# Two attention layers, a mixed SSD/MLA layer and a gated feed-forward

A Trainium2 kernel in Tile, and a series of changes to it. Each change is traced through the code, then its result is given.

The kernel keeps activations transposed, with 128 channels on the partitions and up to 1024 tokens along the free dimension, and it splits fp32 operands into high and low F32R parts so that `mm3` multiplies them in three TensorE passes. `layer` runs twice, `mix` runs the SSD and latent-attention heads, and a closing block runs 22 gated feed-forward features in pairs. TensorE writes PSUM tiles, ScalarE and VectorE evacuate, split and normalise them, and DMAs on the sync queue stream weights and residuals. Many SBUF tiles come from pool `L` by tag, each tag with a fixed number of slots, and the normalised input of each token half sits in `HT`. The dependences recorded between tile accesses order the engines, and a slot is reused once all accesses to its earlier tile are done.

## The inputs

The reference program's inputs, by name, type and shape:

~~~text
x: float32 [1, 1024, 1024]
c: float32 [1, 1024]
w_ada: float32 [2, 1024, 3072]
b_ada: float32 [2, 3072]
norm_g: float32 [2, 1024]
w_in: float32 [2, 1024, 3600]
conv_w: float32 [2, 4, 1024]
w_gk: float32 [2, 16, 256]
b_gk: float32 [2, 256]
gla_norm_g: float32 [2, 128]
qn_g: float32 [2, 64]
kn_g: float32 [2, 64]
lam_q1: float32 [2, 64]
lam_k1: float32 [2, 64]
lam_q2: float32 [2, 64]
lam_k2: float32 [2, 64]
diff_norm_g: float32 [2, 128]
w_out: float32 [2, 1024, 1024]
positions_2: int32 [1, 1024]
norm_mix_pre_2: float32 [1, 1024]
norm_mix_post_2: float32 [1, 1024]
norm_ffn_pre_2: float32 [1, 1024]
norm_ffn_post_2: float32 [1, 1024]
w_in_2: float32 [1, 1024, 2212]
mla_q_norm_2: float32 [1, 256]
mla_w_q_up_2: float32 [1, 256, 768]
mla_kv_norm_2: float32 [1, 128]
mla_w_kv_up_2: float32 [1, 128, 1024]
sc_conv_w_2: float32 [1, 3, 256]
ssd_conv_w_2: float32 [1, 4, 768]
ssd_conv_b_2: float32 [1, 768]
ssd_dt_bias_2: float32 [1, 4]
ssd_a_log_2: float32 [1, 4]
ssd_d_2: float32 [1, 4]
ssd_norm_2: float32 [1, 256]
w_out_2: float32 [1, 1024, 1024]
ffn_w_up_2: float32 [1, 1024, 5632]
ffn_conv_w_2: float32 [1, 3, 5632]
ffn_conv_b_2: float32 [1, 5632]
ffn_w_down_2: float32 [1, 2816, 1024]
~~~

## The kernel

This version passes the check below. Parts that the changes do not touch are left out, as marked.

~~~python
import math
from contextlib import ExitStack
import numpy as np
import concourse.bass as bass
import concourse.tile as tile
from concourse import mybir
from concourse.masks import make_identity
F32 = mybir.dt.float32
F32R = mybir.dt.float32r
BF16 = mybir.dt.bfloat16
I32 = mybir.dt.int32
AF = mybir.ActivationFunctionType
ALU = mybir.AluOpType
AX = mybir.AxisListType
PSUM = bass.MemoryType.PSUM
DRAM = bass.MemoryType.DRAM
P = 128
D = 1024
S = 1024
KT = D // P
HALF = 512
NF = 22
WR = 2
EPS = 1e-6
NEG = -1.0e30
MAGIC = float(0x5F3759DF)
PI_SAFE = 3.1415925
def _vec_index():
    off, idx = 0, {}
    def put(name, n):
        nonlocal off
        idx[name] = off
        off += n
# ... lines 34 to 60 left out
VIDX, NVEC = _vec_index()
def build(ctx, tc, io, out, upto=99, dbg=None):
    nc = tc.nc
    V, A, T, G = nc.vector, nc.scalar, nc.tensor, nc.gpsimd
    const = ctx.enter_context(tc.tile_pool(name="const", bufs=1))
    wpool = ctx.enter_context(tc.tile_pool(name="wpool", bufs=2))
    small = ctx.enter_context(tc.tile_pool(name="small", bufs=4))
    dpool = ctx.enter_context(tc.tile_pool(name="dpool", bufs=1, space=DRAM))
    vec = const.tile([P, NVEC], F32, name="vec")
    nc.sync.dma_start(vec, io["vec"])
    def col(name, i=0, p0=0, p1=P):
        j = VIDX[name] + i
        return vec[p0:p1, j:j + 1]
    def col_block(name):
        return vec[:, VIDX[name]:VIDX[name] + KT]
    ident = const.tile([P, P], F32, name="ident")
    make_identity(nc, ident)
    ident_b = const.tile([P, P], BF16, name="ident_b")
    V.tensor_copy(ident_b, ident)
    ones_d = const.tile([P, P], F32, name="ones_d")
    G.memset(ones_d, 1.0 / D)
    ones_h = const.tile([P, P], F32, name="ones_h")
    G.memset(ones_h, 1.0 / 128)
    bones = const.tile([P, P], F32R, name="bones")
# ... lines 85 to 87 left out
    sel = const.tile([P, 4, P], F32, name="sel")
    for j in range(4):
        V.tensor_copy(sel[:, j, :].rearrange("p (g c) -> p g c", c=32), ident[:, 32 * j:32 * j + 32].unsqueeze(1).to_broadcast([P, 4, 32]))
    half = const.tile([P, P], BF16, name="half")
    G.memset(half, 0.0)
    G.memset(half[0:64, 64:128], NEG)
    tri = const.tile([P, P], BF16, name="tri")
    G.memset(tri, 0.0)
    G.affine_select(out=tri, in_=tri, compare_op=ALU.is_ge, fill=NEG, base=0, pattern=[[-1, P]], channel_multiplier=1)
    trit = const.tile([P, P], BF16, name="trit")
    G.memset(trit, 0.0)
    G.affine_select(out=trit, in_=trit, compare_op=ALU.is_ge, fill=NEG, base=0, pattern=[[1, P]], channel_multiplier=-1)
    def rows(shape=(P, S), dt=F32):
        return dpool.tile(list(shape), dt)
    def transpose(dst, src):
        n = src.shape[0]
        T.transpose(dst, src, ident[:n, :n])
    def load_w(src, kt, m=P, pool=None, tag="w", bufs=3, tiles=None):
        hi, lo = tiles or ((pool or wpool).tile([P, kt, m], F32R, tag=tag + e, name="w" + e, bufs=bufs) for e in "hl")
        n = kt * m
        fh, fl = (t.rearrange("p k m -> p (k m)") for t in (hi, lo))
        for a in range(0, n, HALF):
            b = min(n, a + HALF)
            raw = wpool.tile([P, HALF], F32, tag="wr", name="wr", bufs=WR)[:, :b - a]
            nc.sync.dma_start(raw, src[:, a:b])
            with tc.high_priority(offset=150):
                A.activation(fh[:, a:b], raw, AF.Copy)
                V.tensor_tensor(fl[:, a:b], raw, fh[:, a:b].bitcast(F32), ALU.subtract)
        return hi, lo
    def mm3(ps, w, r, start, stop):
        (wh, wl), (rh, rl) = w, r
        T.matmul(ps, wh, rh, start=start, stop=False)
        T.matmul(ps, wh, rl, start=False, stop=False)
        T.matmul(ps, wl, rh, start=False, stop=stop)
    def split(hi, lo, src):
        A.activation(hi, src, AF.Copy)
        V.tensor_tensor(lo, src, hi.bitcast(F32), ALU.subtract)
    def rstd_y(pss, dsts, y, eps=None):
        b = pss[0].shape[1] // 32
        n = b * len(pss)
        x, t = (small.tile([P, 64], F32, tag=f"nw{i}", name=f"nw{i}", bufs=2)[:, :n] for i in range(2))
        for i, (ps, d) in enumerate(zip(pss, dsts)):
            V.transpose(out=d, in_=ps)
            v = d.rearrange("p (b c) -> p b c", c=32)[:, :, 0]
            if eps is None:
                V.tensor_scalar(x[:, i * b:(i + 1) * b], v, EPS, None, ALU.add)
            else:
                V.tensor_tensor(x[:, i * b:(i + 1) * b], v, eps[:, i * b:(i + 1) * b], ALU.add)
        V.tensor_scalar(y.bitcast(I32), x.bitcast(I32), -0.5, MAGIC, ALU.mult, ALU.add)
        for _ in range(3):
            V.tensor_tensor(t, y, y, ALU.mult)
            V.scalar_tensor_tensor(t, x, -0.5, t, ALU.mult, ALU.mult)
            V.scalar_tensor_tensor(y, t, 1.5, y, ALU.add, ALU.mult)
    def spread(dst, y):
        V.transpose(out=dst, in_=y.unsqueeze(2).to_broadcast([P, y.shape[1], 32]))
    def rstd(pss, dsts, eps=None):
        b = pss[0].shape[1] // 32
        y = small.tile([P, 64], F32, tag="nw2", name="nw2", bufs=2)[:, :b * len(pss)]
        rstd_y(pss, dsts, y, eps)
        for i, d in enumerate(dsts):
            spread(d, y[:, i * b:(i + 1) * b])
    def softmax_rows(bank, dst, nk, passes, mask, sums):
        scs = []
        mx = small.tile([P, 2], F32, tag="mx", name="mx")
        for i, n0 in enumerate(range(0, nk, HALF)):
            n1 = min(nk, n0 + HALF)
            last = n1 == nk
            sc = bank()
            for e, (lw, r) in enumerate(passes):
                T.matmul(sc[:, :n1 - n0], lw, r[:, n0:n1], start=e == 0, stop=e == len(passes) - 1 and not last)
            if last:
                T.matmul(sc[:, n1 - n0 - P:n1 - n0], mask[0], mask[1], start=False, stop=True)
            V.tensor_reduce(mx[:, i:i + 1], sc[:, :n1 - n0], axis=AX.X, op=ALU.max, negate=True)
            scs.append((sc, n0, n1))
        nb = mx[:, 0:1]
        if len(scs) == 2:
            V.tensor_tensor(nb, nb, mx[:, 1:2], ALU.min)
        for i, (sc, n0, n1) in enumerate(scs):
            A.activation(dst[:, n0:n1], sc[:, :n1 - n0], AF.Exp, bias=nb, accum_out=sums[:, i:i + 1])
    def hsl(hf):
        return slice(hf * HALF, (hf + 1) * HALF)
    HT, hpool = [], []
    for hf in range(2):
        hpool.insert(0, ExitStack())
        hp = hpool[0].enter_context(tc.tile_pool(name=f"H{hf}", bufs=1, side="right"))
        HT.insert(0, [hp.tile([P, KT, HALF], F32R, name=f"H{e}{hf}") for e in "hl"])
    def hk(k, c0, c1):
        hf, o = divmod(c0, HALF)
        return tuple(t[:, k, o:o + c1 - c0] for t in HT[hf])
    def gemm_cols(ps, w, c0, c1, m=P):
        hi, lo = w
        for k in range(KT):
            mm3(ps, (hi[:, k, :m], lo[:, k, :m]), hk(k, c0, c1), k == 0, k == KT - 1)
    class Ns:
        pass
    g = Ns()
    def norm_split(t, xm, k, c0, c1, r, gcol, shift=None):
        V.scalar_tensor_tensor(t, xm, gcol(k), r, ALU.mult, ALU.mult)
        hi, lo = hk(k, c0, c1)
        if shift is None:
            split(hi, lo, t)
        else:
            A.activation(hi, t, AF.Identity, bias=shift(k))
            V.scalar_tensor_tensor(lo, t, shift(k), hi.bitcast(F32), ALU.add, ALU.subtract)
    mods = [[const.tile([P, KT], F32, name=f"mod{l}{p}") for p in range(3)] for l in range(2)]
    g1s = [const.tile([P, KT], F32, name=f"g1_{l}") for l in range(2)]
    PRE = (2, 4, 5)
    pre = {}
    pres = ExitStack()
    with ExitStack() as es:
        prep = pres.enter_context(tc.tile_pool(name="prep", bufs=1, space=PSUM, reuse_waits="tile"))
        pool = es.enter_context(tc.tile_pool(name="init", bufs=1))
        xt = [pool.tile([P, S], F32, name=f"x{k}") for k in range(KT)]
        crow = pool.tile([P, D], F32, name="crow")
# ... lines 202 to 204 left out
        t = pool.tile([P, S], F32, tag="sq0", name="sq0", bufs=2)
        A.activation(t, crow, AF.Tanh, scale=0.5)
        V.scalar_tensor_tensor(crow, t, 1.0, crow, ALU.add, ALU.mult)
        for j in PRE:
            pre[j] = [prep.tile([P, HALF], F32, name=f"pre{j}{hf}") for hf in range(2)]
        pss = pre[PRE[-1]]
        for k in range(KT):
            t = pool.tile([P, S], F32, tag="sq0", name="sq0", bufs=2)
# ... lines 213 to 215 left out
        rs = [pool.tile([P, HALF], F32, name=f"rs{hf}") for hf in range(2)]
# ... lines 217 to 219 left out
        for k in range(KT):
            acs = []
            for part in range(2):
                wt = pool.tile([P, D], F32, tag="adw", name="adw", bufs=4)
                nc.sync.dma_start(wt, io["w_ada0"][part, k])
                ac = small.tile([P, 1], F32, tag="ac", name="ac")
# ... lines 226 to 233 left out
            for hf in range(2):
                t = pool.tile([P, HALF], F32, tag="nt", name="nt", bufs=2)
# ... lines 236 to 239 left out
    od = dpool.tile([KT, P, S], F32, name="od")
    mixers, mixps = ExitStack(), ExitStack()
    L = mixers.enter_context(tc.tile_pool(name="L", bufs=1, reuse_waits="tile"))
    def wk(dt=F32, shape=(P, S)):
        return L.tile(list(shape), dt, tag="w", name="w", bufs=9)
    def sh(dt=F32, shape=(P, HALF)):
        return L.tile(list(shape), dt, tag="s", name="s", bufs=8)
    def big(tag, dt=F32, shape=(P, S)):
        return L.tile(list(shape), dt, tag=tag, name=tag, bufs={"w": 9, "p": 4, "ev": 2, "z": 2, "ah": 2, "al": 2}.get(tag, 1))
    def long():
        return big("al", F32, (P, HALF))
# ... lines 251 to 256 left out
    pm = mixps.enter_context(tc.tile_pool(name="pm", bufs=1, space=PSUM, reuse_waits="tile"))
    pc = mixps.enter_context(tc.tile_pool(name="pc", bufs=3, space=PSUM, reuse_waits="tile"))
    pt = mixps.enter_context(tc.tile_pool(name="pt", bufs=2, space=PSUM, reuse_waits="tile"))
    px = mixps.enter_context(tc.tile_pool(name="px", bufs=1, space=PSUM, reuse_waits="tile"))
    g.one_mm = False
    turns = {}
    def turn(name, n):
        turns[name] = (turns.get(name, -1) + 1) % n
        return turns[name]
    def mm_tile():
        return pm.tile([P, HALF], F32, tag="mb" if not g.one_mm and turn("mm", 2) else "ma", name="mm")
    def sc_tile():
        if g.one_mm and turn("sc", 4) == 3:
            return pm.tile([P, HALF], F32, tag="mb", name="sc")
        return pc.tile([P, HALF], F32, tag="sc", name="sc")
    def proj_steps(src, dst):
        w = load_w(src, KT)
        for hf in range(2):
            ps = mm_tile()
            gemm_cols(ps, w, hf * HALF, (hf + 1) * HALF)
            A.activation(dst[:, hsl(hf)], ps, AF.Copy)
            yield
    def proj(src, dst):
        for _ in proj_steps(src, dst):
            pass
    def tokens(dst, src, scale=1.0):
        for q in range(2):
            ps = pt.tile([P, 4, P], F32, tag="tp", name="tp")
            for i in range(4):
                transpose(ps[:, i, :], src[:, (4 * q + i) * P:(4 * q + i + 1) * P])
            A.activation(dst[:, 4 * q:4 * q + 4, :], ps, AF.Copy, scale=scale)
    def silu2(z):
        for hf in range(2):
            t, zh = sh(), z[:, hsl(hf)]
            A.activation(t, zh, AF.Tanh, scale=0.5)
            V.scalar_tensor_tensor(zh, t, 1.0, zh, ALU.add, ALU.mult)
    def token_cols(v, n):
        ps = px.tile([P, 4] + list(n), F32, tag="ax", name="tc")
        for j in range(4):
            T.matmul(ps[:, j], sel[:, j, :], v, start=True, stop=True)
        return ps
    def group_rstd(srcs, ones, c0=0, c1=S, eps=None, scale=1.0):
        pss, rs = [], []
        for src in srcs:
            for a in range(c0, c1, HALF):
                n = min(HALF, c1 - a)
                ps = pt.tile([P, HALF], F32, tag="tp", name="ms")[:, :n]
# ... lines 304 to 320 left out
    def headnorm(os_, ones, gcol, zs, dsts, c0=0, c1=S, direct=False, eps=None):
        if eps is not None:
            e = small.tile([P, 32], F32, tag="ec", name="ec", bufs=2)[:, :(c1 - c0) // 32]
# ... lines 324 to 336 left out
    def load_o(k, c0, c1):
        raw = sh()[:, :c1 - c0]
        nc.sync.dma_start(raw, od[k][:, c0:c1])
        split(*hk(k, c0, c1), raw)
    def sumsq(acc, src, first):
        if first:
            A.activation(acc, src, AF.Square)
        else:
            t = sh()[:, :acc.shape[1]]
            A.activation(t, src, AF.Square)
            V.tensor_tensor(acc, acc, t, ALU.add)
    def col_mean(acc):
        ps = px.tile([P, HALF], F32, tag="ax", name="nps")[:, :acc.shape[1]]
        T.matmul(ps, ones_d, acc, start=True, stop=True)
        return ps
    def slabs(tiles, n):
        return [t[:, a:a + n] for t in tiles for a in range(0, S, n)][:KT]
    cact2 = big("x4")
# ... lines 355 to 357 left out
    def ada_later(layer):
        if not later or layer == 0 and later[0][:2] == (1, 2):
            return
        l, part, k = later.pop(0)
        ac = small.tile([P, 2], F32, tag="ac2", name="ac")
        for i in range(2):
            wt = sh()
            nc.sync.dma_start(wt, io["w_ada1"][3 * l + part - 2, k, i])
            V.scalar_tensor_tensor(wt, wt, 0.5, cact2[:, hsl(i)], ALU.mult, ALU.mult, accum_out=ac[:, i:i + 1])
        b = VIDX[f"b_ada{l}"] + part * KT + k
        V.scalar_tensor_tensor(mods[l][part][:, k:k + 1], ac[:, 0:1], vec[:, b:b + 1], ac[:, 1:2], ALU.add, ALU.add)
    def layer(l, xsrc, xdst):
        lam_init = 0.8 - 0.6 * math.exp(-0.3 * l)
        win = io["w_in"][l]
        def conv_silu(j, ci):
            u = preu.pop(j, None) if l == 0 else None
            if u is None:
                u = big("p")
                proj(win[j], u)
            acc = wk()
            cw = lambda tap: col(f"conv{l}", tap * 8 + ci)
            A.activation(acc, u, AF.Copy, scale=cw(3))
            for s in (1, 2, 3):
                V.scalar_tensor_tensor(acc[:, s:], u[:, :S - s], cw(3 - s), acc[:, s:], ALU.mult, ALU.add)
            silu2(acc)
            ada_later(l)
            ada_later(l)
            return acc
        lv = VIDX[f"lam{l}"]
        lp = small.tile([64, 2], F32, tag="lp", name="lp", bufs=1)
        V.tensor_tensor(lp[:, 0:1], vec[0:64, lv:lv + 1], vec[0:64, lv + 1:lv + 2], ALU.mult)
        V.tensor_tensor(lp[:, 1:2], vec[0:64, lv + 2:lv + 3], vec[0:64, lv + 3:lv + 4], ALU.mult)
        lps = px.tile([P, 2], F32, tag="ax", name="ax")
        T.matmul(lps, ones_d[0:64], lp, start=True, stop=True)
        le = small.tile([P, 2], F32, tag="le", name="le", bufs=1)
        A.activation(le, lps, AF.Exp, scale=float(D))
        nlam = const.tile([P, 1], F32, name=f"nlam{l}")
        V.scalar_tensor_tensor(nlam, le[:, 1:2], -lam_init, le[:, 0:1], ALU.add, ALU.subtract)
        dg = const.tile([P, 1], F32, name=f"dg{l}")
        V.tensor_scalar(dg, col(f"diff_g{l}"), 0.5 * (1.0 - lam_init), None, ALU.mult)
        qg = const.tile([P, 1], F32, name=f"qg{l}")
        V.tensor_scalar(qg, col(f"qn{l}"), 0.125, None, ALU.mult)
        kg = col(f"kn{l}")
        gg = const.tile([P, 1], F32, name=f"gg{l}")
        V.tensor_scalar(gg, col(f"gla_g{l}"), 0.5, None, ALU.mult)
        graw = wpool.tile([P, KT, 16], F32, tag="wr", name="wr", bufs=WR)
# ... lines 404 to 416 left out
        GQ, GK, GV, GZ, DQ, DK, DV, DZ = 0, 2, 4, 8, 12, 16, 20, 24
        def gla_pair(p):
            mn = wk()
            ab = wk()
            for hf in range(2):
                ps = px.tile([P, HALF], F32, tag="ax", name="ax")
# ... lines 423 to 434 left out
            a = L.tile([P, 16], F32, tag="ga", name="ga", bufs=2)
# ... lines 436 to 450 left out
            for t in range(8):
                for c in range(2):
                    n = 2 * t + c
                    rs = slice(64 * c, 64 * c + 64)
                    ups = px.tile([P, 2, P], F32, tag="ax", name="ax")
# ... lines 456 to 467 left out
            for qt in range(4):
# ... lines 469 to 474 left out
                ops = px.tile([P, 4, 2, 64], F32, tag="ax", name="ax")
# ... lines 476 to 487 left out
        def diff_prep(h):
            res = Ns()
            res.eps = small.tile([P, 8], F32, tag="el", name="el", bufs=2)
# ... lines 491 to 515 left out
            for hf in range(2):
# ... lines 517 to 519 left out
                ps = pt.tile([P, 4, P], F32, tag="tp", name="tp")
# ... lines 521 to 524 left out
        def diff_attn(r, o, sb):
            attn = []
            for i in (2 * sb, 2 * sb + 1):
                nk = (i + 1) * P
                ls = small.tile([P, 2, 2], F32, tag="ls", name="ls")
# ... lines 530 to 538 left out
                cf = small.tile([P, 1], F32, tag="cf", name="cf")
# ... lines 540 to 543 left out
            pv = pv_tile()
            def mm(kb, c0, ah, al, start, stop):
                mm3(pv[:, c0:], (r.vh[:, kb, :], r.vl[:, kb, :]), (ah, al), start, stop)
            weighted(attn, sb, mm)
            A.activation(o[:, sb * 256:(sb + 1) * 256], pv, AF.Copy)
            ada_later(l)
        def out_part(c0, c1, xs):
# ... lines 551 to 558 left out
            for m in range(KT):
                xo = big("ah", F32, (P, HALF))[:, :n]
                nc.sync.dma_start(xo, xsrc[m][:, c0:c1])
                V.tensor_tensor(xs[m], xs[m], xo, ALU.add)
                nc.sync.dma_start(xdst[m][:, c0:c1], xs[m])
                sumsq(acc, xs[m], m == 0)
            r = long()[:, :n]
            rstd([col_mean(acc)], [r])
            for k in range(KT):
                if l == 0:
                    norm_split(sh()[:, :n], xs[k], k, c0, c1, r, lambda k: g1s[1][:, k:k + 1], lambda k: mods[1][0][:, k:k + 1])
                else:
                    norm_split(sh()[:, :n], xs[k], k, c0, c1, r, lambda k: col("mix_pre", k))
        gla_pair(0)
        gla_pair(1)
        for h in range(4):
            r = diff_prep(h)
            o = wk()
            if h < 3:
                for sb in range(4):
                    diff_attn(r, o, sb)
            else:
                diff_attn(r, o, 0)
                diff_attn(r, o, 1)
# ... lines 583 to 585 left out
            if h < 3:
                headnorm([o], ones_h, dg, [z], [4 + h], eps=r.eps)
        if l == 0:
            V.scalar_tensor_tensor(g1s[1], mods[1][1], 1.0, col_block("norm_g1"), ALU.add, ALU.mult)
        def operand(c0, c1):
            for k in range(7):
                load_o(k, c0, c1)
            headnorm([o], ones_h, dg, [z], [7], c0, c1, True, r.eps)
        operand(0, HALF)
        diff_attn(r, o, 2)
        diff_attn(r, o, 3)
        operand(HALF, S)
        out_part(0, HALF, slabs([big("ev"), big("ev"), wk(), wk()], HALF))
        out_part(HALF, S, slabs([wk() for _ in range(4)], HALF))
    def pv_tile():
        if turn("pv", 2) == 0:
            g.pv = px.tile([P, HALF], F32, tag="ax", name="pv")
        i = turns["pv"]
        return g.pv[:, 256 * i:256 * i + 256]
    def weighted(attn, sb, mm):
        last = 2 * sb
        for k0 in range(0, last + 2, 2):
            ah = big("ah", F32R, (P, 4, P))
            al = big("al", F32R, (P, 4, P))
            tp = pt.tile([P, 4, P], F32, tag="tp", name="tp")
            for kb in range(2):
                for e in range(2):
                    if k0 < last or e >= kb:
                        transpose(tp[:, 2 * kb + e, :], attn[e][:, (k0 + kb) * P:(k0 + kb + 1) * P])
            for c0, c1 in ((0, 4),) if k0 < last else ((0, 2), (3, 4)):
                split(ah[:, c0:c1], al[:, c0:c1], tp[:, c0:c1])
            for kb in range(2):
                c0 = P if k0 == last and kb else 0
                h, lo = (t.rearrange("p c q -> p (c q)")[:, 256 * kb + c0:256 * kb + 256] for t in (ah, al))
                mm(k0 + kb, c0, h, lo, k0 + kb == 0, k0 + kb == last + 1)
    xd = dpool.tile([KT, P, S], F32, name="xd0")
    xd1 = dpool.tile([KT, P, S], F32, name="xd1")
    xd2 = dpool.tile([KT, P, S], F32, name="xd2")
    yff = [const.tile([P, 16], F32, name=f"yff{i}") for i in range(2)]
    layer(0, io["xT"], xd)
    layer(1, xd, xd1)
    FIRST = (0, NF, 1, NF + 1)
    first = {}
    def mix():
        SSD, SC, CQ, CKV, KR = 0, 8, 14, 16, 17
        win = io["w_in2"]
        qd = dpool.tile([8, 96, S], F32, name="qd")
        kd = dpool.tile([8, 64, S], F32, name="kd")
        krd = dpool.tile([32, S], F32, name="krd")
        vd = dpool.tile([8, P, 8, 64], F32, name="vd")
        kr = big("vl")
        proj(win[KR], kr)
        cos, sin = ([big(t, F32, (P, HALF)) for _ in range(2)] for t in ("ah", "al"))
        c1 = float(np.float32(6.28125))
        c2 = float(np.float32(2.0 * math.pi - c1))
        c2 = float(np.float32(int(c2 * 2**22) / 2**22))
        c3 = float(2.0 * math.pi - c1 - c2)
        for hf in range(2):
            pi_, ang, kq = sh(I32), sh(), sh()
            nc.sync.dma_start(pi_, io["pos"][0:1, hsl(hf)].to_broadcast([P, HALF]))
            V.tensor_copy(ang, pi_)
            V.tensor_scalar(ang, ang, col("inv_freq"), None, ALU.mult)
            V.tensor_scalar(kq, ang, 1.0 / (2.0 * math.pi), 12582912.0, ALU.mult, ALU.add)
            V.tensor_scalar(kq, kq, -12582912.0, None, ALU.add)
            for cc in (c1, c2, c3):
                V.scalar_tensor_tensor(ang, kq, -cc, ang, ALU.mult, ALU.add)
# ... lines 652 to 656 left out
        def latent(j, n, ones, gain, scale):
            us = []
            for i in range(n):
                u = big("ev")
                proj(win[j + i], u)
                us.append(u)
            res = [(wk(F32R), wk(F32R)) for _ in us]
            for hf, r in enumerate(group_rstd([us], ones, scale=scale)):
                for i, u in enumerate(us):
                    uh = u[:, hsl(hf)]
                    V.scalar_tensor_tensor(uh, uh, gain[:, i:i + 1], r, ALU.mult, ALU.mult)
                    split(res[i][0][:, hsl(hf)], res[i][1][:, hsl(hf)], uh)
            return res
        def up(ps, w, k0, lat, hf):
            for k, (hi, lo) in enumerate(lat):
                mm3(ps, (w[0][:, k0 + k, :], w[1][:, k0 + k, :]), (hi[:, hsl(hf)], lo[:, hsl(hf)]), k == 0, k == len(lat) - 1)
        def up_tile():
            return sc_tile() if turn("up", 5) > 1 else mm_tile()
        def load_up(nm, tag):
            return load_w(io[nm], 8, tiles=[big(tag, F32R, (P, 8, P)) for _ in range(2)])
        qgain = small.tile([P, 2], F32, tag="qg", name="qg", bufs=1)
# ... lines 678 to 683 left out
        for hf in range(2):
# ... lines 685 to 687 left out
            V.tensor_tensor(t[64:96], t[64:96], u[64:96], ALU.add)
            nc.sync.dma_start(krd[:, hsl(hf)], t[64:96])
        for t in range(8):
            ps, e = up_tile(), sh()
            a, b = (c[:, t * P:(t + 1) * P] for c in ckv[0])
            vh, vl = (w[:, 4:8, :].rearrange("p k m -> p (k m)") for w in wkv)
            T.matmul(ps, a, vh, start=True, stop=False)
            T.matmul(ps, a, vl, start=False, stop=False)
            T.matmul(ps, b, vh, start=False, stop=True)
            A.activation(e, ps, AF.Copy)
            nc.sync.dma_start(vd[:, :, t, :].rearrange("h p c -> p h c"), e.rearrange("p (h c) -> p h c", h=8))
        for w, lat, dst in ((wkv, ckv, kd), (wqn, cq, qd)):
            for p in range(4):
                for hf in range(2):
                    ps, t = up_tile(), sh()
                    up(ps, w, p * len(lat), lat, hf)
                    A.activation(t, ps, AF.Copy)
                    nc.sync.dma_start(dst[2 * p:2 * p + 2, 0:64, hsl(hf)], t)
        for quad in range(2):
            for hf in range(2):
# ... lines 708 to 712 left out
                V.tensor_tensor(t, t, u, ALU.add)
                nc.sync.dma_start(qd[4 * quad:4 * quad + 4, 64:96, hsl(hf)], t)
        dt, ab, u1 = (big("p", F32, (4, S)) for _ in range(3))
        dtb = col("dt_bias", 0, 0, 4)
        A.activation(ab, kr[0:4], AF.Abs, bias=dtb)
        A.activation(ab, ab, AF.Exp, scale=-1.0)
        V.tensor_scalar(u1, ab, 1.0, None, ALU.add)
        V.scalar_tensor_tensor(ab, u1, -1.0, ab, ALU.add, ALU.subtract, reverse1=True)
        A.activation(u1, u1, AF.Ln)
        V.tensor_tensor(u1, u1, ab, ALU.add)
        V.tensor_scalar(dt, kr[0:4], dtb, 0.0, ALU.add, ALU.max)
        V.tensor_tensor(dt, dt, u1, ALU.add)
        ea = small.tile([4, 1], F32, tag="ea", name="ea", bufs=1)
        A.activation(ea, col("a_log", 0, 0, 4), AF.Exp)
        V.tensor_scalar(ab, dt, ea, -1.0, ALU.mult, ALU.mult)
        acs = big("vh", F32, (4, S))
        smask = sh(BF16, (4, S))
        G.memset(smask, 1.0)
        G.memset(smask.rearrange("p (c t) -> p c t", t=P)[:, :, 0], 0.0)
        V.tensor_tensor_scan(acs, smask, ab, 0.0, ALU.mult, ALU.add)
        acs2 = big("vl", F32R, (P, S))
        G.memset(acs2.bitcast(F32), 0.0)
        A.activation(acs2[0:4], acs, AF.Copy)
        V.tensor_tensor(acs2[32:36], acs, acs2[0:4].bitcast(F32), ALU.subtract)
        pick = small.tile([P, 4], F32R, tag="pick", name="pick", bufs=1)
        V.tensor_tensor(pick, ident[:, 0:4], ident[:, 32:36], ALU.add)
        dps = pt.tile([P, 2, 8, 4], F32, tag="tp", name="dps")
        for c in range(8):
            transpose(dps[:, 0, c, :], dt[:, c * P:(c + 1) * P])
            transpose(dps[:, 1, c, :], acs[:, c * P:(c + 1) * P])
        dtc, nacs, aend, wend, dec = (L.tile([P, 8, 4], F32, name=f"dt{i}") for i in range(5))
        V.tensor_copy(dtc, dps[:, 0])
        V.tensor_scalar(nacs, dps[:, 1], -1.0, None, ALU.mult)
        def acs_rows(ps, h, hf, mask):
            T.matmul(ps, pick[:, h:h + 1].to_broadcast([P, P]), acs2[:, hsl(hf)], start=True, stop=not mask)
            if mask:
                T.matmul(ps, ident_b, trit.unsqueeze(1).to_broadcast([P, 4, P]), start=False, stop=True)
        def conv_silu(ci):
            u = big("ev")
            proj(win[SSD + 2 + ci], u)
            acc = wk()
            cw = lambda tap: col("ssd_conv", tap * 6 + ci)
            A.activation(acc, u, AF.Identity, scale=cw(3), bias=col("ssd_conv_b", ci))
            for s_ in (1, 2, 3):
                V.scalar_tensor_tensor(acc[:, s_:], u[:, :S - s_], cw(3 - s_), acc[:, s_:], ALU.mult, ALU.add)
            for hf in range(2):
                t, ah = sh(), acc[:, hsl(hf)]
                A.activation(t, ah, AF.Tanh, scale=0.5)
                V.tensor_scalar(t, t, 0.5, 0.5, ALU.mult, ALU.add)
                V.tensor_tensor(ah, ah, t, ALU.mult)
            return acc
        mts = big("x4", F32, (P, 8, P))
        imt = 0
        ys = []
        for gi in range(2):
            xs = conv_silu(gi)
            Bm = conv_silu(2 + gi)
            Cm = conv_silu(4 + gi)
            xt_ = wk(shape=(P, 8, P))
            bt = wk(shape=(P, 8, P))
            tokens(xt_, xs)
            tokens(bt, Bm)
            dcs = []
            E = big("p")
            for j in range(2):
                h = 2 * gi + j
                dc = wk(shape=(P, 8, P))
                for hf in range(2):
                    ps = px.tile([P, 4, P], F32, tag="ax", name="ax")
                    acs_rows(ps, h, hf, False)
                    V.tensor_copy(aend[:, 4 * hf:4 * hf + 4, h], ps[:, :, P - 1])
                    js = slice(64 * j, 64 * j + 64)
                    A.activation(E[js, hsl(hf)], ps[js].rearrange("p c t -> p (c t)"), AF.Exp)
                    ps2 = px.tile([P, 4, P], F32, tag="ax", name="ax")
                    acs_rows(ps2, h, hf, True)
                    for c in range(4):
                        A.activation(dc[:, 4 * hf + c, :], ps2[:, c, :], AF.Exp, bias=nacs[:, 4 * hf + c, h:h + 1])
# ... lines 790 to 800 left out
            for c in range(7):
                st = px.tile([P, P], F32, tag="ax", name="ax")
# ... lines 803 to 810 left out
            for hf in range(2):
                yo = pt.tile([P, 4, P], F32, tag="tp", name="yo")
# ... lines 813 to 823 left out
                yd = pc.tile([P, 4, P], F32, tag="sc", name="yd")
                for c in range(4):
                    cc = 4 * hf + c
                    gp = px.tile([P, P], F32, tag="ax", name="ax")
# ... lines 828 to 862 left out
        def head(h):
            r = Ns()
            r.j = h % 2
            if r.j == 0:
                g.rl = small.tile([P, 2, 8, 2], F32, tag="rl", name="rl", bufs=2)
# ... lines 868 to 885 left out
        def mla(r, o, sb):
# ... lines 887 to 894 left out
            pv = pv_tile()
            def mm(kb, c0, ah, al, start, stop):
                T.matmul(pv[:, c0:], r.v[:, kb, :], ah, start=start, stop=False)
                T.matmul(pv[:, c0:], r.v[:, kb, :], al, start=False, stop=stop)
# ... lines 899 to 902 left out
        def scaled(o, rl, c0, c1):
            b0, n = c0 // P, (c1 - c0) // P
            l = small.tile([P, 2, 8], F32, tag="lc", name="lc", bufs=2)[:, :, :n]
# ... lines 906 to 908 left out
            y = small.tile([P, 32], F32, tag="yl", name="yl", bufs=2)[:, :4 * n]
# ... lines 910 to 943 left out
        def operand(c0, c1, o):
            for k in (0, 1, 4, 5, 6, 7):
                load_o(k, c0, c1)
            split(*hk(3, c0, c1), next(scaled(o, r0.rl, c0, c1))[1])
        def take(steps, n=1):
            for _ in range(n):
                next(steps, None)
# ... lines 951 to 985 left out
    with ExitStack() as es:
        pm = es.enter_context(tc.tile_pool(name="Fpm", bufs=4, space=PSUM, reuse_waits="tile"))
        pd = es.enter_context(tc.tile_pool(name="Fpd", bufs=3, space=PSUM, reuse_waits="tile"))
        px = es.enter_context(tc.tile_pool(name="Fpx", bufs=1, space=PSUM, reuse_waits="tile"))
        u_tile = wk
        def cv_tile():
            return big("ev" if turn("cv", 3) else "x4")
        pre2 = {j: u_tile() for j in FIRST}
# ... lines 994 to 997 left out
        def up_half(w, u, hf):
            ps = pm.tile([P, HALF], F32, tag="mm", name="mm")
            gemm_cols(ps, w, hf * HALF, (hf + 1) * HALF)
            V.tensor_tensor(u[:, hsl(hf)], ps, rff[:, hsl(hf)], ALU.mult)
        def conv(j, u, c0, c1):
            acc = cv_tile()[:, :c1 - c0]
            cw = lambda tap: col("ffn_conv", tap * 2 * NF + j)
            A.activation(acc, u[:, c0:c1], AF.Identity, scale=cw(2), bias=col("ffn_conv_b", j))
            for s_ in (1, 2):
                o = s_ if c0 == 0 else 0
                V.scalar_tensor_tensor(acc[:, o:], u[:, c0 + o - s_:c1 - s_], cw(2 - s_), acc[:, o:], ALU.mult, ALU.add)
            return acc
        def g_tiles():
            tile_ = (lambda dt: big("z", dt)) if turn("g", 3) == 2 else wk
            return tile_(F32R), tile_(F32R)
        def gated(f, ug, uu, gh, gl, c0, c1):
            ga = conv(f, ug, c0, c1)
            ua = conv(NF + f, uu, c0, c1)
            A.activation(ga, ga, AF.Silu)
            V.tensor_tensor(ga, ga, ua, ALU.mult)
            split(gh[:, c0:c1], gl[:, c0:c1], ga)
        def load_d(f):
            return load_w(io["w_down"][f], 1, D, tiles=[big("p", F32R, (P, 1, D)) for _ in range(2)])
        ya = {}
        def yat(m, c0, c1):
            hf, o = divmod(c0, HALF)
            if (m, hf) not in ya:
                if m < 6:
                    ya[m, hf] = sh() if m < 4 else big(("ah", "al")[m - 4], F32, (P, HALF))
                else:
                    y = big(("vh", "vl")[m - 6])
                    ya[m, 0], ya[m, 1] = y[:, hsl(0)], y[:, hsl(1)]
            return ya[m, hf][:, o:o + c1 - c0]
        def down(gs, m, c0, c1, first):
            n = c1 - c0
            ps = pd.tile([P, HALF], F32, tag="dn", name="dn")[:, :n]
            for i, (gh, gl, w) in enumerate(gs):
                ms = slice(m * P, (m + 1) * P)
                mm3(ps, (w[0][:, 0, ms], w[1][:, 0, ms]), (gh[:, c0:c1], gl[:, c0:c1]), i == 0, i == 1)
            y = yat(m, c0, c1)
            if first:
                V.tensor_copy(y, ps)
            else:
                V.tensor_tensor(y, ps, y, ALU.add)
        for hf in range(2):
            for j in FIRST:
                up_half(ws[j], pre2[j], hf)
        def up_tile(j):
            u = pre2.pop(j, None)
            if u is None:
                w = load_w(io["w_up"][j], KT)
                u = u_tile()
                for hf in range(2):
                    up_half(w, u, hf)
            return u
        for f0 in range(0, NF - 2, 2):
            gs = []
            for f in (f0, f0 + 1):
                ug = up_tile(f)
                uu = up_tile(NF + f)
                gh, gl = g_tiles()
                gated(f, ug, uu, gh, gl, 0, S)
                gs.append((gh, gl))
            gs = [(gh, gl, load_d(f0 + i)) for i, (gh, gl) in enumerate(gs)]
            for m in range(KT):
                for hf in range(2):
                    down(gs, m, hf * HALF, (hf + 1) * HALF, f0 == 0)
        last = (NF - 2, NF - 1)
        us = {j: u_tile() for f in last for j in (f, NF + f)}
        gs = [g_tiles() for f in last]
        sqt = [t.bitcast(F32) for t in g_tiles()]
        xo = {}
        def ups(hf):
            for i, f in enumerate(last):
                for j in (f, NF + f):
                    up_half(load_w(io["w_up"][j], KT), us[j], hf)
                gated(f, us[f], us[NF + f], gs[i][0], gs[i][1], hf * HALF, (hf + 1) * HALF)
        def downs(c0, c1, on_pe):
            n = c1 - c0
            ps = px.tile([P, HALF], F32, tag="ax", name="nps")[:, :n]
            if not on_pe:
                acc = cv_tile()[:, :n]
            for m in range(KT):
                down(gs, m, c0, c1, False)
                y = yat(m, c0, c1)
                t = sqt[m % 2][:, hsl(m // 2 % 2)][:, :n]
                A.activation(acc if m == 0 and not on_pe else t, y, AF.Square)
                if on_pe:
                    T.matmul(ps, ones_d, t, start=m == 0, stop=m == KT - 1)
                elif m:
                    V.tensor_tensor(acc, acc, t, ALU.add)
            if not on_pe:
                T.matmul(ps, ones_d, acc, start=True, stop=True)
            return ps
        def scale_of(ps):
            r = cv_tile()[:, :ps.shape[1]]
            rstd([ps], [r])
            return r
        def finish(c0, c1, r):
            for m in range(KT):
                y = yat(m, c0, c1)
                V.scalar_tensor_tensor(y, y, col("ffn_post", m), r, ALU.mult, ALU.mult)
                V.tensor_tensor(y, y, xo[m, c0 // HALF][:, c0 % HALF:c0 % HALF + c1 - c0], ALU.add)
                nc.sync.dma_start(out[m][:, c0:c1], y)
        ups(0)
        gs = [gs[i] + (load_d(f),) for i, f in enumerate(last)]
        hpool[0].close()
        xp = es.enter_context(tc.tile_pool(name="X", bufs=1, side="right", reuse_waits="tile"))
        for h in range(2):
            xt = xp.tile([P, KT, HALF], F32, name=f"xo{h}")
            for m in range(KT):
                xo[m, h] = xt[:, m, :]
                nc.sync.dma_start(xo[m, h], xd2[m][:, hsl(h)])
        ups(1)
        ps = downs(0, HALF, False)
        r1 = scale_of(ps)
        ps = downs(HALF, HALF + 256, True)
        r2 = scale_of(ps)
        ps3 = downs(HALF + 256, S, True)
        finish(0, HALF, r1)
        finish(HALF, HALF + 256, r2)
        finish(HALF + 256, S, scale_of(ps3))
    hpool[1].close()
    mixers.close()
    if dbg is not None:
        src = {1: xd, 2: xd1, 25: xd2}.get(upto, od)
        for k in range(KT):
            nc.sync.dma_start(dbg[k], src[k])
def _cols(w, cols, kt):
    m = w[:, cols]
    return np.ascontiguousarray(m.reshape(kt, P, -1).transpose(1, 0, 2).reshape(P, -1))
def _chan(v):
    return np.asarray(v).reshape(-1, P).T
def _rep(v):
    v = np.asarray(v).reshape(-1)
    return np.tile(v, P // v.size)[:, None]
def _pad(v, p0=0):
    r = np.zeros((P, 1), np.float32)
    v = np.asarray(v).reshape(-1)
    r[p0:p0 + v.size, 0] = v
    return r
def layout(inputs):
# ... lines 1140 to 1142 left out
    def put(name, arr):
        vec[:, VIDX[name]:VIDX[name] + arr.shape[1]] = arr
    put("c", _chan(i["c"]))
    for l in range(2):
# ... lines 1147 to 1206 left out
def kernel(**inputs):
    import concourse.bacc as bacc
    from concourse.bass_utils import run_bass_kernel_spmd
    arrays = {f"in_{k}_dram": v for k, v in layout(inputs).items()}
    nc = bacc.Bacc("TRN2", target_bir_lowering=False, num_devices=1)
    io = {k[3:-5]: nc.dram_tensor(k, v.shape, mybir.dt.from_np(v.dtype), kind="ExternalInput").ap() for k, v in arrays.items()}
    out = nc.dram_tensor("out_0_dram", (KT, P, S), F32, kind="ExternalOutput").ap()
    with tile.TileContext(nc) as tc, ExitStack() as ctx:
        build(ctx, tc, io, out)
    r = run_bass_kernel_spmd(nc, [arrays], core_ids=[0])
    return np.ascontiguousarray(np.asarray(r.results[0]["out_0_dram"]).reshape(D, S).T).reshape(1, S, D)
~~~

## The check

Each version is built for the chip and then run in the instruction-level simulator with its race detector on. The run must end, and the outputs must be finite and agree with the reference within bounds. A version can fail by a data race (a PSUM bank conflict among them), a semaphore race, a deadlock, NaN or inf, wrong values, a read of memory that it has not written, or a refusal by the build. The simulator fills memory that was never written with NaN and refuses most reads of bytes that still belong to an earlier tile. Tile gives a tile its slot at its first write; tiles of one tag take their slots in the order in which the code first writes them, while other ready work may be reordered; a deadlock over slots is found when the kernel is built.

## Change 1, to the kernel above

This one passes the check and is taken as given; a later change starts from it.

~~~diff
--- before.py
+++ after.py
@@ -1093,8 +1093,8 @@
             r = cv_tile()[:, :ps.shape[1]]
             rstd([ps], [r])
             return r
-        def finish(c0, c1, r):
-            for m in range(KT):
+        def finish(c0, c1, r, ms=range(KT)):
+            for m in ms:
                 y = yat(m, c0, c1)
                 V.scalar_tensor_tensor(y, y, col("ffn_post", m), r, ALU.mult, ALU.mult)
                 V.tensor_tensor(y, y, xo[m, c0 // HALF][:, c0 % HALF:c0 % HALF + c1 - c0], ALU.add)
~~~

## Change 2, on top of change 1

~~~diff
--- before.py
+++ after.py
@@ -608,15 +608,14 @@
             ah = big("ah", F32R, (P, 4, P))
             al = big("al", F32R, (P, 4, P))
             tp = pt.tile([P, 4, P], F32, tag="tp", name="tp")
+            bs = [(kb, e) for kb in range(2) for e in range(2) if k0 < last or e >= kb]
+            for c, (kb, e) in enumerate(bs):
+                transpose(tp[:, c, :], attn[e][:, (k0 + kb) * P:(k0 + kb + 1) * P])
+            n = len(bs)
+            split(ah[:, :n], al[:, :n], tp[:, :n])
             for kb in range(2):
-                for e in range(2):
-                    if k0 < last or e >= kb:
-                        transpose(tp[:, 2 * kb + e, :], attn[e][:, (k0 + kb) * P:(k0 + kb + 1) * P])
-            for c0, c1 in ((0, 4),) if k0 < last else ((0, 2), (3, 4)):
-                split(ah[:, c0:c1], al[:, c0:c1], tp[:, c0:c1])
-            for kb in range(2):
-                c0 = P if k0 == last and kb else 0
-                h, lo = (t.rearrange("p c q -> p (c q)")[:, 256 * kb + c0:256 * kb + 256] for t in (ah, al))
+                c0 = P if n == 3 and kb else 0
+                h, lo = (t.rearrange("p c q -> p (c q)")[:, 256 * kb:256 * kb + 256 - c0] for t in (ah, al))
                 mm(k0 + kb, c0, h, lo, k0 + kb == 0, k0 + kb == last + 1)
     xd = dpool.tile([KT, P, S], F32, name="xd0")
     xd1 = dpool.tile([KT, P, S], F32, name="xd1")
@@ -1050,27 +1049,33 @@
                 for hf in range(2):
                     up_half(w, u, hf)
             return u
-        for f0 in range(0, NF - 2, 2):
+        def pair_down(gs, f0, hfs):
+            for hf in hfs:
+                for m in range(KT):
+                    down(gs, m, hf * HALF, (hf + 1) * HALF, f0 == 0)
+        def pair(f0, tiles):
             gs = []
             for f in (f0, f0 + 1):
                 ug = up_tile(f)
                 uu = up_tile(NF + f)
-                gh, gl = g_tiles()
+                gh, gl = tiles()
                 gated(f, ug, uu, gh, gl, 0, S)
                 gs.append((gh, gl))
-            gs = [(gh, gl, load_d(f0 + i)) for i, (gh, gl) in enumerate(gs)]
-            for m in range(KT):
-                for hf in range(2):
-                    down(gs, m, hf * HALF, (hf + 1) * HALF, f0 == 0)
+            return [(gh, gl, load_d(f0 + i)) for i, (gh, gl) in enumerate(gs)]
+        for f0 in range(0, NF - 4, 2):
+            pair_down(pair(f0, g_tiles), f0, range(2))
+        ahead = iter([[wk(F32R), wk(F32R)], [big("z", F32R), big("z", F32R)]])
+        before = pair(NF - 4, lambda: next(ahead))
         last = (NF - 2, NF - 1)
         us = {j: u_tile() for f in last for j in (f, NF + f)}
-        gs = [g_tiles() for f in last]
-        sqt = [t.bitcast(F32) for t in g_tiles()]
+        sqt = [u_tile() for _ in range(2)]
         xo = {}
         def ups(hf):
-            for i, f in enumerate(last):
+            for f in last:
                 for j in (f, NF + f):
                     up_half(load_w(io["w_up"][j], KT), us[j], hf)
+        def gates(hf):
+            for i, f in enumerate(last):
                 gated(f, us[f], us[NF + f], gs[i][0], gs[i][1], hf * HALF, (hf + 1) * HALF)
         def downs(c0, c1, on_pe):
             n = c1 - c0
@@ -1100,21 +1105,30 @@
                 V.tensor_tensor(y, y, xo[m, c0 // HALF][:, c0 % HALF:c0 % HALF + c1 - c0], ALU.add)
                 nc.sync.dma_start(out[m][:, c0:c1], y)
         ups(0)
-        gs = [gs[i] + (load_d(f),) for i, f in enumerate(last)]
         hpool[0].close()
         xp = es.enter_context(tc.tile_pool(name="X", bufs=1, side="right", reuse_waits="tile"))
-        for h in range(2):
-            xt = xp.tile([P, KT, HALF], F32, name=f"xo{h}")
-            for m in range(KT):
-                xo[m, h] = xt[:, m, :]
-                nc.sync.dma_start(xo[m, h], xd2[m][:, hsl(h)])
-        ups(1)
+        gs = [[xp.tile([P, S], F32R, name=f"g{e}{i}") for e in "hl"] for i in range(2)]
+        gates(0)
+        gs = [(*gs[i], load_d(f)) for i, f in enumerate(last)]
+        xt = xp.tile([P, KT, HALF], F32, name="xo0")
+        for m in range(KT):
+            xo[m, 0] = xt[:, m, :]
+            nc.sync.dma_start(xo[m, 0], xd2[m][:, hsl(0)])
+        pair_down(before, NF - 4, (0,))
         ps = downs(0, HALF, False)
         r1 = scale_of(ps)
+        finish(0, HALF, r1)
+        ups(1)
+        gates(1)
+        for m in range(0, KT, 2):
+            t = u_tile()
+            for i in range(2):
+                xo[m + i, 1] = t[:, hsl(i)]
+                nc.sync.dma_start(xo[m + i, 1], xd2[m + i][:, hsl(1)])
+        pair_down(before, NF - 4, (1,))
         ps = downs(HALF, HALF + 256, True)
         r2 = scale_of(ps)
         ps3 = downs(HALF + 256, S, True)
-        finish(0, HALF, r1)
         finish(HALF, HALF + 256, r2)
         finish(HALF + 256, S, scale_of(ps3))
     hpool[1].close()
~~~

The change packs the transposed blocks in `weighted` and reorders the feed-forward tail, so that the first half finishes before `ups(1)`. Two things are to be checked: whether the `p` slots for the last `load_d` calls come free without waiting on matmuls queued behind `downs(0, HALF, False)`, and whether the diagonal `mm` for `kb` 1 reads the block its transpose filled.

`load_d` takes two `p` tiles per feature, and `p` has four slots. `before = pair(NF - 4, lambda: next(ahead))` loads features 18 and 19, so its weights hold all four. Their last readers are the matmuls of `pair_down(before, NF - 4, (1,))`, far below. The `load_d(f)` calls for features 20 and 21 ask for four more.

Each `down` first writes a `dn` tile, and one tag's tiles are first written in code order. The eight of `downs(0, HALF, False)` precede those of the `(1,)` call, and the first of them needs `w[0]` of feature 20. So `A.activation(fh[:, a:b], raw, AF.Copy)` for feature 20 waits for a `p` slot, that slot waits for the `(1,)` matmuls, these wait behind the `dn` tiles of `downs`, and `downs` waits for that activation. Feature 20's two raw pieces hold both `wr` slots, so feature 21's first load waits as well.

On the diagonal `attn[1]` for `kb` 1 lands in block 2, and the slice 256:384 reads block 2, so that place holds. The circle over `p` remains, and the build cannot schedule it.

Verdict: it deadlocks.

Result: the version deadlocked.

~~~text
DeadlockException: Deadlock detected!
Tile wr_21247 (needed by I-21248, InstDMACopy from kernel.py::112) is waiting for a slot of tag 'wr' (without tag= or offset=, a tile's tag is its name) of pool 'wpool' (bufs=2); all of that tag's slots are held by wr_21237, wr_21241.
Tile p_21235 (needed by I-21239, InstActivation from kernel.py::114) is waiting for a slot of tag 'p' (without tag= or offset=, a tile's tag is its name) of pool 'L' (bufs=4); all of that tag's slots are held by p_21033, p_21034, p_21043, p_21044.
If the tiles on a line above must be live at the same time, raise bufs= for their tag or give some of them another tag.
  line 1228, in kernel: with tile.TileContext(nc) as tc, ExitStack() as ctx:
~~~

## Change 3, to the kernel above

~~~diff
--- before.py
+++ after.py
@@ -608,15 +608,14 @@
             ah = big("ah", F32R, (P, 4, P))
             al = big("al", F32R, (P, 4, P))
             tp = pt.tile([P, 4, P], F32, tag="tp", name="tp")
+            bs = [(kb, e) for kb in range(2) for e in range(2) if k0 < last or e >= kb]
+            for c, (kb, e) in enumerate(bs):
+                transpose(tp[:, c, :], attn[e][:, (k0 + kb) * P:(k0 + kb + 1) * P])
+            n = len(bs)
+            split(ah[:, :n], al[:, :n], tp[:, :n])
             for kb in range(2):
-                for e in range(2):
-                    if k0 < last or e >= kb:
-                        transpose(tp[:, 2 * kb + e, :], attn[e][:, (k0 + kb) * P:(k0 + kb + 1) * P])
-            for c0, c1 in ((0, 4),) if k0 < last else ((0, 2), (3, 4)):
-                split(ah[:, c0:c1], al[:, c0:c1], tp[:, c0:c1])
-            for kb in range(2):
-                c0 = P if k0 == last and kb else 0
-                h, lo = (t.rearrange("p c q -> p (c q)")[:, 256 * kb + c0:256 * kb + 256] for t in (ah, al))
+                c0 = P if n == 3 and kb else 0
+                h, lo = (t.rearrange("p c q -> p (c q)")[:, 256 * kb:256 * kb + 256 - c0] for t in (ah, al))
                 mm(k0 + kb, c0, h, lo, k0 + kb == 0, k0 + kb == last + 1)
     xd = dpool.tile([KT, P, S], F32, name="xd0")
     xd1 = dpool.tile([KT, P, S], F32, name="xd1")
~~~

The change writes the needed transposes in `weighted` to consecutive blocks of `tp` and splits them with one call. Two things are to be checked: whether the slice of `ah` and `al` for `kb` 1 on the diagonal holds the block of `attn[1]` that `pv[:, c0:]` needs, and whether `split` and `mm` read only blocks written in that iteration.

On the diagonal, where `k0 == last`, the test `e >= kb` leaves `bs` as (0, 0), (0, 1), (1, 1). `n` is 3, and `attn[1]` for `kb` 1 is transposed into block 2 of `tp`. For that `kb`, `c0` is 128 and the slice `256 * kb:256 * kb + 256 - c0` is 256:384, exactly block 2. Its 128 columns match `pv[:, c0:]`, the second query block, which belongs to `attn[1]`. Off the diagonal `bs` has four entries in the order `2 * kb + e`, `c0` is 0, and the slices are 0:256 and 256:512.

The transposes fill blocks 0 to `n - 1` of `tp`. `split` reads `tp[:, :n]` and writes `ah[:, :n]` and `al[:, :n]`, which is 384 columns on the diagonal and 512 elsewhere. The two `mm` calls read 0:256 and 256:384, or all 512, so block 3 is untouched on the diagonal. The data dependences run transposes, ScalarE copy, VectorE subtract, matmul. The matmul with `start` covers all 256 columns of `pv`, so the 128-wide diagonal step adds onto sums already there.

Verdict: it passes the check.

Result: the version passed the check.

## Change 4, on top of change 3

~~~diff
--- before.py
+++ after.py
@@ -1049,27 +1049,33 @@
                 for hf in range(2):
                     up_half(w, u, hf)
             return u
-        for f0 in range(0, NF - 2, 2):
+        def pair_down(gs, f0, hfs):
+            for hf in hfs:
+                for m in range(KT):
+                    down(gs, m, hf * HALF, (hf + 1) * HALF, f0 == 0)
+        def pair(f0, tiles):
             gs = []
             for f in (f0, f0 + 1):
                 ug = up_tile(f)
                 uu = up_tile(NF + f)
-                gh, gl = g_tiles()
+                gh, gl = tiles()
                 gated(f, ug, uu, gh, gl, 0, S)
                 gs.append((gh, gl))
-            gs = [(gh, gl, load_d(f0 + i)) for i, (gh, gl) in enumerate(gs)]
-            for m in range(KT):
-                for hf in range(2):
-                    down(gs, m, hf * HALF, (hf + 1) * HALF, f0 == 0)
+            return [(gh, gl, load_d(f0 + i)) for i, (gh, gl) in enumerate(gs)]
+        for f0 in range(0, NF - 4, 2):
+            pair_down(pair(f0, g_tiles), f0, range(2))
+        ahead = iter([[wk(F32R), wk(F32R)], [big("z", F32R), big("z", F32R)]])
+        before = pair(NF - 4, lambda: next(ahead))
         last = (NF - 2, NF - 1)
         us = {j: u_tile() for f in last for j in (f, NF + f)}
-        gs = [g_tiles() for f in last]
-        sqt = [t.bitcast(F32) for t in g_tiles()]
+        sqt = [u_tile() for _ in range(2)]
         xo = {}
         def ups(hf):
-            for i, f in enumerate(last):
+            for f in last:
                 for j in (f, NF + f):
                     up_half(load_w(io["w_up"][j], KT), us[j], hf)
+        def gates(hf):
+            for i, f in enumerate(last):
                 gated(f, us[f], us[NF + f], gs[i][0], gs[i][1], hf * HALF, (hf + 1) * HALF)
         def downs(c0, c1, on_pe):
             n = c1 - c0
@@ -1092,28 +1098,38 @@
             r = cv_tile()[:, :ps.shape[1]]
             rstd([ps], [r])
             return r
-        def finish(c0, c1, r):
-            for m in range(KT):
+        def finish(c0, c1, r, ms=range(KT)):
+            for m in ms:
                 y = yat(m, c0, c1)
                 V.scalar_tensor_tensor(y, y, col("ffn_post", m), r, ALU.mult, ALU.mult)
                 V.tensor_tensor(y, y, xo[m, c0 // HALF][:, c0 % HALF:c0 % HALF + c1 - c0], ALU.add)
                 nc.sync.dma_start(out[m][:, c0:c1], y)
+        def residual(tile_, hf, ms):
+            for m in ms:
+                t = tile_()
+                for i in range(2):
+                    xo[m + i, hf] = t[:, hsl(i)]
+                    nc.sync.dma_start(xo[m + i, hf], xd2[m + i][:, hsl(hf)])
         ups(0)
-        gs = [gs[i] + (load_d(f),) for i, f in enumerate(last)]
         hpool[0].close()
         xp = es.enter_context(tc.tile_pool(name="X", bufs=1, side="right", reuse_waits="tile"))
-        for h in range(2):
-            xt = xp.tile([P, KT, HALF], F32, name=f"xo{h}")
-            for m in range(KT):
-                xo[m, h] = xt[:, m, :]
-                nc.sync.dma_start(xo[m, h], xd2[m][:, hsl(h)])
+        gs = [[xp.tile([P, S], F32R, name=f"g{e}{i}") for e in "hl"] for i in range(2)]
+        gates(0)
+        gs = [(*gs[i], load_w(io["w_down"][f], 1, D, tiles=[xp.tile([P, 1, D], F32R, name=f"d{e}{i}") for e in "hl"])) for i, f in enumerate(last)]
+        pair_down(before, NF - 4, (0,))
+        ps = downs(0, HALF, False)
+        residual(cv_tile, 0, (0, 2))
+        r1 = scale_of(ps)
+        finish(0, HALF, r1, range(4))
+        residual(cv_tile, 0, (4, 6))
+        finish(0, HALF, r1, range(4, KT))
         ups(1)
-        ps = downs(0, HALF, False)
-        r1 = scale_of(ps)
+        gates(1)
+        residual(u_tile, 1, range(0, KT, 2))
+        pair_down(before, NF - 4, (1,))
         ps = downs(HALF, HALF + 256, True)
         r2 = scale_of(ps)
         ps3 = downs(HALF + 256, S, True)
-        finish(0, HALF, r1)
         finish(HALF, HALF + 256, r2)
         finish(HALF + 256, S, scale_of(ps3))
     hpool[1].close()
~~~

The change reorders the feed-forward tail to finish the first half before `ups(1)`, puts the last gates and down weights in `xp`, and loads residuals through `residual`. Two things are to be checked: whether the `ev` and `x4` slots taken by `residual` and `r1` come free without waiting on later work, and whether the `g` and `d` tiles fit the space `hpool[0]` releases.

`cv_tile` cycles `x4`, `ev`, `ev` over one `x4` and two `ev` slots, so each tile can follow the third tile before it. The order is `acc` of `downs(0, HALF, False)`, two residual tiles, `r1`, two more residual tiles. The first two follow `ga` and `ua` of the last `gated` in `gates(0)`. `r1` follows `acc`, and its first write reads the `ps` made by the matmul that read `acc`. The last two follow the first two, last read by `finish(0, HALF, r1, range(4))`. Every release is earlier in the code.

`before` keeps all four `p` slots until its `(1,)` call, but features 20 and 21 load into `d` tiles. Of nine `w` slots, `before`, `us`, `sqt` and `rff` hold 2 + 4 + 2 + 1; the four second-half residuals use the slot of `rff` after `ups(1)` and those of `us` after `gates(1)`.

`HT[0]` is two tiles of 16 KiB per partition, 32 KiB in all. Four `g` and four `d` tiles of 4 KiB also make 32 KiB. `ups(0)` is the last reader of `HT[0]`, because `ups(1)` takes columns from `HALF` and so reads `HT[1]`.

Verdict: it passes the check.

Result: the version passed the check.

## Change 5, on top of change 4

~~~diff
--- before.py
+++ after.py
@@ -1130,6 +1130,7 @@
         ps = downs(HALF, HALF + 256, True)
         r2 = scale_of(ps)
         ps3 = downs(HALF + 256, S, True)
+        finish(0, HALF, r1)
         finish(HALF, HALF + 256, r2)
         finish(HALF + 256, S, scale_of(ps3))
     hpool[1].close()
~~~

The change adds a call `finish(0, HALF, r1)` after the last `downs`, keeping the two earlier calls that cover the same columns. Two things are to be checked: whether the `ev` and `x4` slots of `r1` and the first-half `xo` tiles can stay held that long, and whether each `y` of the first half is scaled and given its residual exactly once.

`r1` and the four first-half residual tiles are five tiles over two `ev` slots and one `x4` slot. The added call reads all five and requests no tile of its own. For `m` 0 to 3 it needs `y`, `r1` and the first two residual tiles, all ready once `finish(0, HALF, r1, range(4))` has stored `y`. The scheduler may move such ready work ahead, so those two slots come free, `residual(cv_tile, 0, (4, 6))` loads, and `m` 4 to 7 follow the same way. No circle of slots forms.

`yat(m, 0, HALF)` returns the same cached tile on every call, and `finish` works on it in place: `y` becomes `y * ffn_post * r1`, then the residual is added. The calls with `range(4)` and `range(4, KT)` already visit each of the eight `m` once. The added call uses the default `range(KT)` and visits all eight again, so the finished value is scaled a second time and given its residual a second time. Its DMA stores that over `out[m][:, 0:512]`, and the first 512 of 1024 tokens end wrong.

Verdict: it gives wrong values.

Result: the version gave wrong values.

~~~text
output 0 (1, 1024, 1024): relative error 4.855e-01 (under 2e-2 is asked for); farthest at (0, 459, 176): -73.05126953125 for -241.92440795898438
~~~

## Change 6, on top of change 4

~~~diff
--- before.py
+++ after.py
@@ -608,14 +608,15 @@
             ah = big("ah", F32R, (P, 4, P))
             al = big("al", F32R, (P, 4, P))
             tp = pt.tile([P, 4, P], F32, tag="tp", name="tp")
-            bs = [(kb, e) for kb in range(2) for e in range(2) if k0 < last or e >= kb]
-            for c, (kb, e) in enumerate(bs):
-                transpose(tp[:, c, :], attn[e][:, (k0 + kb) * P:(k0 + kb + 1) * P])
-            n = len(bs)
-            split(ah[:, :n], al[:, :n], tp[:, :n])
             for kb in range(2):
-                c0 = P if n == 3 and kb else 0
-                h, lo = (t.rearrange("p c q -> p (c q)")[:, 256 * kb:256 * kb + 256 - c0] for t in (ah, al))
+                for e in range(2):
+                    if k0 < last or e >= kb:
+                        transpose(tp[:, 2 * kb + e, :], attn[e][:, (k0 + kb) * P:(k0 + kb + 1) * P])
+            for c0, c1 in ((0, 4),) if k0 < last else ((0, 2), (3, 4)):
+                split(ah[:, c0:c1], al[:, c0:c1], tp[:, c0:c1])
+            for kb in range(2):
+                c0 = P if k0 == last and kb else 0
+                h, lo = (t.rearrange("p c q -> p (c q)")[:, 256 * kb + c0:256 * kb + 256] for t in (ah, al))
                 mm(k0 + kb, c0, h, lo, k0 + kb == 0, k0 + kb == last + 1)
     xd = dpool.tile([KT, P, S], F32, name="xd0")
     xd1 = dpool.tile([KT, P, S], F32, name="xd1")
~~~

The change puts the transposes in `weighted` back at block `2 * kb + e` of `tp`, with two `split` calls on the diagonal. Two things are to be checked: whether the `split` ranges avoid any block of `tp` that no transpose wrote, and whether the diagonal slice of `ah` and `al` for `kb` 1 starts at the block holding `attn[1]`.

On the diagonal, where `k0 == last`, the test `e >= kb` allows `kb` 0 with `e` 0 and 1, and `kb` 1 with `e` 1. At `2 * kb + e` these fill blocks 0, 1 and 3 of `tp`, and block 2 stays unwritten. The `split` ranges there are (0, 2) and (3, 4), so they read blocks 0, 1 and 3 and fill the same blocks of `ah` and `al`. Where `k0 < last` all four transposes run, and the single range (0, 4) reads four written blocks.

For `kb` 1 on the diagonal `c0` is 128, so the slice `256 * kb + c0:256 * kb + 256` is 384:512, which is block 3 and holds `attn[1]`. Its 128 columns meet the 128 of `pv[:, c0:]`, the second query block. For `kb` 0 the slice is 0:256, blocks 0 and 1, against all 256 columns of `pv`. Off the diagonal `kb` 1 reads 256:512. Columns 256:384 of the diagonal `ah` and `al` are never read. The `c0` left by the `split` loop is reassigned before `mm` uses it, so each matmul reads written blocks of the right query.

Verdict: it passes the check.

Result: the version passed the check.
